# A change to a kernel

A Trainium2 kernel in raw Bass. Each change is traced through the code before it is run; then its result is given, and at the end why.

## The inputs

From the reference program:

~~~python
D_MODEL = 2048
BATCH = 1
SEQ = 256
DEPTH = 2
HEAD_DIM = 128
N_HEADS = D_MODEL // HEAD_DIM
BLOCK = 128
GRID_W = 64
ROW_WIN = 8
COL_WIN = 16
A_HEADS = N_HEADS // 2
B_HEADS = N_HEADS // 2
DIFF_QK_DIM = HEAD_DIM // 2
LAMBDA_INIT = 0.2
C_HEADS = N_HEADS // 2
C_PATTERNS = ((128, 1), (512, 4), (2048, 16))
C_GROUPS = len(C_PATTERNS)
D_HEADS = N_HEADS // 2
D_KV_HEADS = D_HEADS // 4
D_HALF_WINDOW = 128
ROPE_THETA = 500000.0
ROPE_FRACTION = 4
RMS_EPS = 1e-6
NEG_INF = -1e30
EVEN_IN_WIDTHS = (
    A_HEADS * HEAD_DIM, A_HEADS * HEAD_DIM, A_HEADS * HEAD_DIM, A_HEADS * HEAD_DIM,
    B_HEADS * 2 * DIFF_QK_DIM, B_HEADS * 2 * DIFF_QK_DIM, B_HEADS * HEAD_DIM, B_HEADS * HEAD_DIM,
)
EVEN_OUT = A_HEADS * HEAD_DIM + B_HEADS * HEAD_DIM
ODD_OUT = C_HEADS * HEAD_DIM + D_HEADS * HEAD_DIM
kernel_name = "hybrid_natten_diff_dilated_swa_encoder"
_drawn_inputs = setup_inputs
def setup_inputs(seed: int = 0) -> dict:
    key = jax.random.key(seed)
    ks = jax.random.split(key, 16)
    d = D_MODEL
    def nrm(k, shape, scale):
        return jax.random.normal(k, shape, jnp.float32) * scale
    even_in = sum(EVEN_IN_WIDTHS)
    odd_in = sum(ODD_IN_WIDTHS)
    return {
        "x": nrm(ks[0], (BATCH, SEQ, D_MODEL), 1.0),
        "l0_pre_g": 1.0 + nrm(ks[1], (d,), 0.05),
        "l0_w_in": nrm(ks[2], (d, even_in), d ** -0.5),
        "l0_rpb": nrm(ks[3], (A_HEADS, 2 * ROW_WIN - 1, 2 * COL_WIN - 1), 0.5),
        "l0_lam_q1": nrm(ks[4], (DIFF_QK_DIM,), 0.1),
        "l0_lam_k1": nrm(ks[5], (DIFF_QK_DIM,), 0.1),
        "l0_lam_q2": nrm(ks[6], (DIFF_QK_DIM,), 0.1),
        "l0_lam_k2": nrm(ks[7], (DIFF_QK_DIM,), 0.1),
        "l0_subln_g": 1.0 + nrm(ks[8], (HEAD_DIM,), 0.05),
        "l0_w_out": nrm(ks[9], (EVEN_OUT, d), EVEN_OUT ** -0.5),
        "l0_post_g": 1.0 + nrm(ks[10], (d,), 0.05),
        "l1_pre_g": 1.0 + nrm(ks[11], (d,), 0.05),
        "l1_w_in": nrm(ks[12], (d, odd_in), d ** -0.5),
        "l1_sink": nrm(ks[13], (D_HEADS,), 1.0),
        "l1_w_out": nrm(ks[14], (ODD_OUT, d), ODD_OUT ** -0.5),
        "l1_post_g": 1.0 + nrm(ks[15], (d,), 0.05),
    }
def setup_inputs(seed=0):
    import zlib
    import numpy as np
    out = dict(_drawn_inputs(seed))
    spreads = {}
    factors = {'l1_sink': 8.0}
    for name, (base, spread) in spreads.items():
        noise = np.random.default_rng([zlib.crc32(name.encode()), seed]).standard_normal(out[name].shape)
        drawn = base * np.exp(spread * noise) if base else spread * noise
        out[name] = jnp.asarray(drawn.astype(out[name].dtype))
    for name, factor in factors.items():
        out[name] = (out[name] * factor).astype(out[name].dtype)
    return out
~~~

## The kernel

This version passes the check below. Parts that the changes do not touch are left out, as marked.

~~~python
from contextlib import ExitStack
import math
import numpy as np
import concourse.bass as bass
from concourse import mybir
ALU = mybir.AluOpType
ACT = mybir.ActivationFunctionType
AX_X = mybir.AxisListType.X
F32 = mybir.dt.float32
F32R = mybir.dt.float32r
P = 128
SEQ = 256
D_MODEL = 2048
NT = SEQ // P
KT = D_MODEL // P
NB = 512
CK = 4
CHUNKS = KT // CK
HEAD = 128
UH = NB // HEAD
BODY = 3 * CHUNKS
RAW = 4
SPLIT = 3
NEG = -1.0e30
EPS = 1e-6
OUT_BLOCKS = D_MODEL // NB
GRID_W = 64
ROWS = SEQ // GRID_W
RPB_R, RPB_C = 15, 31
# ... lines 30 to 33 left out
CREDITED = ("o_full", "o_taken", "pt_full", "pt_ready", "probs_ready", "unit_done", "o_squared", "roped")
BODIES = (5, 8)
LAYER_CHUNKS = [n * BODY + CHUNKS + OUT_BLOCKS * CHUNKS for n in BODIES]
CHUNK0 = (0, LAYER_CHUNKS[0])
ALL_CHUNKS = sum(LAYER_CHUNKS)
OUT_ORDER = ([(0, c) for c in range(3)] + [(1, c) for c in range(3)] + [(0, 3), (1, 3)]
# ... lines 40 to 57 stand in the diff
class Unit:
    def __init__(self, kind, layer, body, index, step=0, mask=None):
        self.kind, self.layer, self.mask = kind, layer, mask
        self.step = step
        self.body = body + step
        self.index = index + step
        self.heads = 8 if kind == "D" else UH
    def head(self, j):
        return CREDIT + UH * self.index + j
    def plain(self, j):
        return UH * self.index + j - (2 * UH if self.layer else 0)
    def diff(self, j):
# ... lines 70 to 75 stand in the diff
    ("A", 0, 1, 0, 2, None), ("B", 0, 3, 2, 2, None),
    ("W", 1, 1, 4, 2, "mask_w"), ("G", 1, 3, 6, 2, "mask_g1"), ("G", 1, 5, 8, 2, "mask_g2"),
    ("D", 1, 7, 10, 1, "mask_d"),
]
def build(nc, weights, x_turned, x_nat, x_perm, consts, identity, pre_g, post_g, rpb, lam, subln, sink, out):
    with ExitStack() as ctx:
        def sb(name, shape, dt=F32):
            return ctx.enter_context(nc.sbuf_tensor(name, shape, dt))
# ... lines 84 to 86 left out
        raw = sb("raw", [P, RAW, CK * NB])
        w_hi = sb("w_hi", [P, SPLIT, CK * NB], F32R)
        w_lo = sb("w_lo", [P, SPLIT, CK * NB], F32R)
        act_hi = sb("act_hi", [P, KT, SEQ], F32R)
        act_lo = sb("act_lo", [P, KT, SEQ], F32R)
# ... lines 92 to 101 stand in the diff
        cst = sb("cst", [P, CONST_N])
        postg = sb("postg", [P, D_MODEL])
        preg = sb("preg", [P, 2, KT])
        rope_c = sb("rope_c", [P, 256])
        rope_s = sb("rope_s", [P, 256])
        lamv = sb("lamv", [P, 4, 64])
        lamp = sb("lamp", [P, 2, 64])
        lams = sb("lams", [P, 2])
        lame = sb("lame", [P, 2])
        neglam = sb("neglam", [P, 1])
# ... lines 112 to 118 stand in the diff
        var = sb("var", [P, NT])
        warm = sb("warm", [P, 1])
        std = sb("std", [P, NT])
        pre_r = sb("pre_r", [P, NT])
# ... lines 123 to 125 left out
        usum = sb("usum", [P, 16])
# ... lines 127 to 134 left out
        dexp = sb("dexp", [P, 2, 8])
        wexp = sb("wexp", [P, 2, 8])
        wsum = sb("wsum", [P, 8])
        row_sum = sb("row_sum", [P, 32])
# ... lines 139 to 164 stand in the diff
        x_new = [sem(f"x_new{t}") for t in range(NT)]
        landed = [sem(f"landed{i}") for i in range(RAW)]
        bias_in_two = [sem(f"bias_in_two{i}") for i in range(UH)]
        def const(name):
            a, n = CONST_COLS[name]
            return cst[:, a:a + n]
        def loops(eng, layer):
            yield None, 0, 0
            for kind, lay, body, index, count, mask in ATTENTION:
                if lay != layer:
                    continue
                if count == 1:
                    yield Unit(kind, lay, body, index, 0, mask), body, 0
# ... lines 178 to 183 stand in the diff
            def load_x(h):
                sp.dma_start(xT[:, 2 * h:2 * h + 2, :], x_turned[:, 2 * h:2 * h + 2, :]).then_inc(x_in[h], 16)
            for half in range(2):
                load_x(half)
                cols = slice(half * CK * NB // 2, (half + 1) * CK * NB // 2)
                sp.dma_start(raw[:, 0, cols], weights[0][:, cols]).then_inc((S["first_in"], landed[0])[half], 16)
# ... lines 190 to 193 left out
            with sp.Fori(1, ALL_CHUNKS // RAW) as n:
                src = [sp.snap(n * RAW + r) for r in range(RAW)]
                free = [sp.snap(n * RAW + r - RAW + 1) for r in range(RAW)]
                for r in range(RAW):
                    sp.wait_ge(S["lo_ready"], free[r])
                    sp.dma_start(raw[:, r, :], weights[bass.ds(src[r], 1)].rearrange("a p n -> p (a n)")).then_inc(
                        landed[r], 16)
            for t in range(NT):
                for n in range(OUT_BLOCKS):
                    cols = slice(n * NB, (n + 1) * NB)
                    sp.wait_ge(x_new[t], OUT_BLOCKS + n + 1)
                    sp.dma_start(out[t * P:(t + 1) * P, cols], resid[:, t, cols]).then_inc(S["out_sent"], 16)
            sp.wait_ge(S["out_sent"], 16 * NT * OUT_BLOCKS)
        @block.gpsimd
        def _(pool):
            for n, name in enumerate(CREDITED):
# ... lines 210 to 216 stand in the diff
            for h in range(8):
                for t in range(NT):
                    for half in range(2):
                        r = 2 * t + half
                        src = bass.AP(rpb.tensor, h * RPB_R * RPB_C + (7 - r) * RPB_C + 15 - (GRID_W - 1),
                                      [[1, GRID_W], [RPB_C, ROWS], [1, GRID_W]])
# ... lines 223 to 253 stand in the diff
            for layer in range(2):
                for u, _, _ in loops(pool, layer):
                    if u is None or u.kind == "A":
                        continue
                    turns = ((0, NB), (1, NB), (2, 2 * HEAD)) if u.kind == "D" else ((0, NB), (1, NB))
                    for k, (blk, cols) in enumerate(turns):
                        pool.wait_ge(S["proj_ready"], PROJ0[layer] + 3 * u.body - 2 + k)
                        pool.wait_ge(S["roped"], CREDIT + 2 * (u.index - 2) + k)
                        rotate(u, k, blk, cols, HEAD // 2 if layer == 0 else HEAD)
                if layer == 0:
# ... lines 264 to 271 stand in the diff
                if places[0] == (0, 0):
                    pe.wait_ge(S["lo_ready"], g + 1)
                terms = [(kk, t, act_hi, w) for kk, t in places for w in (w_hi, w_lo)]
                terms += [(kk, t, act_lo, w_hi) for kk, t in places]
                for n, (kk, t, a, w) in enumerate(terms):
                    if lower is not None and n == 2 * len(places):
                        pe.wait_ge(S["turn_taken"], lower)
# ... lines 279 to 290 left out
            def first_products(half):
                for a, w, sem_ready, count in ((act_hi, w_hi, ("first_hi", "hi_ready")[half], 1),
# ... lines 293 to 302 left out
            def turn(f, srcs):
                if f >= 2:
                    pe.wait_ge(S["turn_taken"], f - 1)
                for n, src in enumerate(srcs):
                    m = nc.tensor.transpose(bank[f % 2][:, n * P:(n + 1) * P], src, ident[:, :])
                m.then_inc(S["turn_full"], 1)
# ... lines 309 to 318 left out
            def qk_fills(u, fills):
                for f in fills:
                    if u.kind == "D":
                        blk, h0 = ((0, 0), (0, 2), (1, 0), (1, 2), (2, 0))[f]
                        need = (1, 1, 2, 2, 3)[f]
                    else:
                        blk, h0 = ((0, 0), (0, 2), (1, 0), (1, 2))[f]
                        need = (1, 1, 2, 2)[f]
                    if f == 0 and u.kind == "A":
                        pe.wait_ge(S["ident_in"], 16)
                    if f == 0:
                        pe.wait_ge(S["turn_taken"], 16 * u.layer + 8)
                        pe.wait_ge(S["o_taken"], u.head(0))
                    if f >= 2:
                        pe.wait_ge(S["qk_ready"], 4 * u.index + f - 1)
                    if u.kind == "A":
                        pe.wait_ge(S["proj_ready"], PROJ0[0] + 3 * (u.body - 1) + need)
                    else:
                        pe.wait_ge(S["roped"], CREDIT + 2 * (u.index - 2) + need)
                    for n, (h, t) in enumerate(((h0, 0), (h0, 1), (h0 + 1, 0), (h0 + 1, 1))):
                        m = nc.tensor.transpose(bank[f % 2][:, n * P:(n + 1) * P],
# ... lines 340 to 358 stand in the diff
                    pe.wait_ge(S["qk_ready"], 4 * u.index + 4)
                    if j > 0:
                        pe.wait_ge(S["map0_exp"], u.diff(j))
                else:
                    if j > 0:
# ... lines 364 to 372 stand in the diff
                pe.wait_ge(S["probs_ready"], u.head(j) + 1)
                if j > 0:
                    pe.wait_ge(S["o_taken"], u.head(j))
                for t in range(NT):
                    for k in range(1 if u.kind == "G" else NT):
                        w, at = (P, t * P) if u.kind == "G" else (SEQ, k * SEQ + t * P)
                        m = nc.tensor.transpose(X[:, at:at + P], p[:, t * w + k * P:t * w + (k + 1) * P], ident[:, :])
                m.then_inc(S["pt_full"], 1)
            def weigh(u, j):
# ... lines 382 to 385 left out
                for t in range(NT):
                    if u.kind == "G":
                        m = nc.tensor.matmul(X[:, t * P:(t + 1) * P], pT[:, t * P:(t + 1) * P],
                                             unit[:, 2, t, col:col + HEAD], start=True, stop=True)
                    else:
                        for k in range(NT):
                            m = nc.tensor.matmul(X[:, t * P:(t + 1) * P], pT[:, k * SEQ + t * P:k * SEQ + (t + 1) * P],
                                                 unit[:, 2, k, col:col + HEAD], start=(k == 0), stop=(k == NT - 1))
                m.then_inc(S["o_full"], 1)
# ... lines 395 to 405 stand in the diff
                    if u.kind == "B":
                        score_map(u, j, 0)
                    else:
# ... lines 409 to 414 left out
            for layer in range(2):
                if layer == 1:
                    turn_x(1)
                for u, b, i in loops(pe, layer):
                    for h in range(2 * BODY):
                        s, half = divmod(h, 2)
                        blk, c = divmod(s, CHUNKS)
                        if u is None and h < 8:
                            if layer == 1 and 1 <= h <= 6:
                                turn_x(h + 1)
                            pe.wait_ge(S["turn_hi"], 16 * layer + h + 1)
                        attention(u, h)
                        if c == 0 and half == 0:
                            if u is not None:
                                pe.wait_ge(S["proj_ready"], PROJ0[layer] + 3 * (b + i) + blk - 2)
                            elif layer == 1:
                                pe.wait_ge(S["y_scaled"], (3, 4, 2)[blk])
# ... lines 432 to 469 left out
        def _(act):
            def split_hi(at, i=0):
                if at >= ALL_CHUNKS:
                    return
                if at == 0:
                    act.wait_ge(S["first_in"], 16)
                    nc.scalar.activation(w_hi[:, 0, 0:CK * NB // 2], raw[:, 0, 0:CK * NB // 2], ACT.Copy).then_inc(
                        S["first_hi"], 1)
                    act.wait_ge(landed[0], 16)
                    nc.scalar.activation(w_hi[:, 0, CK * NB // 2:], raw[:, 0, CK * NB // 2:], ACT.Copy).then_inc(
# ... lines 480 to 484 left out
                nc.scalar.activation(w_hi[:, at % SPLIT, :], raw[:, at % RAW, :], ACT.Copy).then_inc(S["hi_ready"], 1)
# ... lines 486 to 490 left out
            def exps(u, j):
# ... lines 492 to 494 left out
                if j == 0:
                    act.wait_ge(S["unit_done"], CREDIT + u.index)
# ... lines 497 to 503 left out
                if u.kind == "D":
                    nc.scalar.activation(sinke[:, 2 * j:2 * j + 2], negm[:, 2 * j:2 * j + 2], ACT.Exp,
                                         bias=sinkb[:, j:j + 1]).then_inc(S["sink_ready"], 1)
            def exps_map(u, j, c):
                act.wait_ge(S[f"map{c}_neg"], u.diff(j) + 1)
                act.wait_ge(S["probs_ready"], u.head(j))
                for t in range(NT):
                    m = nc.scalar.activation(scores[:, c, t * SEQ:(t + 1) * SEQ], bank[1 - c][:, t * SEQ:(t + 1) * SEQ],
# ... lines 512 to 520 stand in the diff
                        act.wait_ge(S["o_squared"], CREDIT + u.diff(j))
# ... lines 522 to 528 stand in the diff
                        exps_map(u, j, 0)
                        exps_map(u, j, 1)
                else:
                    for j in u.stages(h, 1):
                        exps(u, j)
                if u.kind == "G" and h == 2 * BODY - 1:
                    act.wait_ge(S["m_diff"], u.index - 5)
                    nc.scalar.activation(wexp[:, :, :], dexp[:, :, :], ACT.Exp).then_inc(S["m_exp"], 1)
            def turned(f, layer):
                if f < 8:
# ... lines 539 to 541 left out
                    m.then_inc(S["turn_hi"], 1)
                    return
                act.wait_ge(S["turn_full"], f + 1 - 8)
                if 16 <= f < 24:
# ... lines 546 to 550 left out
                    m.then_inc(S["turn_hi"], 1)
                    return
                for n in range(2):
                    kt = 2 * (f % 8) + n
                    src, dst = bank[f % 2][:, n * SEQ:(n + 1) * SEQ], act_hi[:, kt, :]
# ... lines 556 to 560 left out
                m.then_inc(S["turn_hi"], 1)
            def pre_squares(layer, t):
                if layer == 1 and t == 0:
                    act.wait_ge(S["gate_done"], CHUNKS)
                    for tile in range(NT):
                        act.wait_ge(x_new[tile], OUT_BLOCKS)
# ... lines 567 to 570 left out
                for n, junk in enumerate((unit_out_flat, unit[:, 2, :, :].rearrange("p t n -> p (t n)"))):
                    src = x_halves[t][n] if layer == 0 else resid[:, t, n * 1024:(n + 1) * 1024]
# ... lines 573 to 581 left out
            for layer in range(2):
# ... lines 583 to 587 left out
                for u, b, i in loops(act, layer):
                    for s in range(BODY):
                        if s in ((5, 8) if u is None else (0, 4, 8)):
                            blk = (2, 0, 1)[s // CHUNKS]
# ... lines 592 to 628 left out
                for s in range(CHUNKS + len(OUT_ORDER)):
# ... lines 630 to 648 left out
                    if s in GATE_SLOTS:
# ... lines 650 to 654 left out
                        src = unit_out_flat if c == 3 else unit[:, c, :, :].rearrange("p t n -> p (t n)")
# ... lines 656 to 665 left out
        def _(dve):
            def split_lo(at, i=0):
                if at >= ALL_CHUNKS:
                    return
                if at == 0:
                    for n, (sem_hi, sem_lo) in enumerate((("first_hi", "first_lo"), ("hi_ready", "lo_ready"))):
                        cols = slice(n * CK * NB // 2, (n + 1) * CK * NB // 2)
                        dve.wait_ge(S[sem_hi], 1)
                        nc.vector.tensor_tensor(w_lo[:, 0, cols], raw[:, 0, cols], w_hi[:, 0, cols].bitcast(F32),
                                                ALU.subtract).then_inc(S[sem_lo], 1)
                    return
                dve.wait_ge(S["hi_ready"], at + BODY * i + 1)
                nc.vector.tensor_tensor(w_lo[:, at % SPLIT, :], raw[:, at % RAW, :],
                                        w_hi[:, at % SPLIT, :].bitcast(F32), ALU.subtract).then_inc(S["lo_ready"], 1)
            def turned(f, layer):
                dve.wait_ge(S["turn_hi"], f + 1)
                if f < 8:
# ... lines 683 to 685 left out
                    m.then_inc(S["turn_taken"], 1)
                    return
                if 16 <= f < 24:
# ... lines 689 to 695 left out
                    m.then_inc(S["turn_taken"], 1)
                    return
                for n in range(2):
                    kt = 2 * (f % 8) + n
                    src, hi, lo = bank[f % 2][:, n * SEQ:(n + 1) * SEQ], act_hi[:, kt, :].bitcast(F32), act_lo[:, kt, :]
                    if layer == 0:
                        m = nc.vector.tensor_tensor(lo.rearrange("p (c b a) -> p c b a", c=4, b=4),
                                                    src.rearrange("p (a b c) -> p c b a", b=4, c=4),
                                                    hi.rearrange("p (c b a) -> p c b a", c=4, b=4), ALU.subtract)
                    else:
# ... lines 706 to 718 stand in the diff
                if u.kind == "A" and j == 0:
                    dve.wait_ge(S["bias_rdy"], UH)
                dve.wait_ge(S["probs_ready"], u.head(j) - 1 if j else u.head(0))
                dst = scores[:, j % 2, 0:NT * w]
                if u.kind == "G":
# ... lines 724 to 726 left out
                else:
                    if u.kind == "A":
                        add = bias_a[:, bass.ds((UH * u.step + j) * NT * SEQ, NT * SEQ)]
                    else:
                        add = const(u.mask)
                    m = nc.vector.scalar_tensor_tensor(dst, Y[:, :], SCALE, add, ALU.mult, ALU.add)
                m.then_inc(S["masked"], 1)
                two = slice(2 * j, 2 * j + 2)
                dve.wait_ge(S["masked"], u.plain(j) + 1)
                nc.vector.reduce_max(rmax[:, two], dst.rearrange("p (t n) -> p t n", t=NT), AX_X).then_inc(S["maxed"], 1)
# ... lines 737 to 740 left out
                else:
                    nc.vector.tensor_scalar(negm[:, two], rmax[:, two], -1.0, None, ALU.mult).then_inc(S["negm_ready"], 1)
            def max_map(u, j, c):
# ... lines 744 to 747 left out
                nc.vector.tensor_scalar(bneg[:, c, :], bmax[:, c, :], -SCALE_B, None, ALU.mult).then_inc(
                    S[f"map{c}_neg"], 1)
            def combine(u, j):
# ... lines 751 to 755 left out
                nc.vector.tensor_scalar(bw[:, :], binv[:, 1, :], neglam[:, 0:1], None, ALU.mult).then_inc(S["b_w"], 1)
                for t in range(NT):
                    sl = slice(t * SEQ, (t + 1) * SEQ)
# ... lines 759 to 763 left out
                for t in range(NT):
                    sl = slice(t * SEQ, (t + 1) * SEQ)
# ... lines 766 to 768 left out
            def take_pT(u, j):
# ... lines 770 to 772 left out
                nc.vector.tensor_copy(pT[:, 0:n], X[:, 0:n]).then_inc(S["pt_ready"], 1)
            def take_out(u, j):
                dve.wait_ge(S["o_full"], u.head(j) + 1)
                src = X[:, 0:NT * HEAD].rearrange("p (t d) -> p t d", t=NT)
                if u.kind == "G":
                    dst = unit_out[:, :, j * HEAD:(j + 1) * HEAD]
                elif u.kind == "D":
                    dst = mix[:, :, 2 * NB + j * HEAD:2 * NB + (j + 1) * HEAD]
                elif u.kind == "W":
                    dst = mix[:, :, bass.ds(NB * u.step + j * HEAD, HEAD)]
                else:
                    dst = mix[:, :, bass.ds(NB * u.index + j * HEAD, HEAD)]
                if u.kind == "B":
                    dve.wait_ge(S["o_squared"], CREDIT + u.diff(j) + 1)
                    nc.vector.tensor_tensor(dst, src, subg[:, :, :], ALU.mult).then_inc(S["o_taken"], 1)
                else:
# ... lines 789 to 795 stand in the diff
                                            1.0, None, ALU.mult).then_inc(S["unit_done"], 1)
                elif u.kind == "D":
                    dve.wait_ge(S["sink_ready"], 8)
                    nc.vector.tensor_tensor(row_sum[:, 16:32], usum[:, :], sinke[:, :], ALU.add).then_inc(S["unit_done"], 1)
                else:
                    n = u.index - 6
                    old_neg = cneg[:, bass.ds(u.step, 1), :].rearrange("p a n -> p (a n)")
                    total = row_sum[:, bass.ds(8 * u.step, 8)]
                    nc.vector.tensor_tensor(newneg[:, :], old_neg, negm[:, 0:8], ALU.min).then_inc(S["m_new"], 1)
                    dve.wait_ge(S["m_new"], n + 1)
                    nc.vector.tensor_tensor(dexp[:, 0, :], newneg[:, :], old_neg, ALU.subtract)
                    nc.vector.tensor_tensor(dexp[:, 1, :], newneg[:, :], negm[:, 0:8], ALU.subtract).then_inc(S["m_diff"], 1)
                    dve.wait_ge(S["m_diff"], n + 1)
                    nc.vector.tensor_scalar(old_neg, newneg[:, :], 1.0, None, ALU.mult)
                    dve.wait_ge(S["m_exp"], n + 1)
                    nc.vector.tensor_tensor(wsum[:, :], usum[:, 0:8], wexp[:, 1, :], ALU.mult)
                    nc.vector.tensor_tensor(total, total, wexp[:, 0, :], ALU.mult).then_inc(S["m_wsum"], 1)
                    dve.wait_ge(S["o_taken"], u.head(UH))
# ... lines 814 to 820 left out
                    m.then_inc(S["m_scaled"], 1)
                    dve.wait_ge(S["m_wsum"], n + 1)
                    nc.vector.tensor_tensor(total, total, wsum[:, :], ALU.add)
                    dve.wait_ge(S["m_scaled"], n + 1)
                    for t in range(NT):
                        old = mix[:, t, bass.ds(NB * u.step, NB)]
                        m = nc.vector.tensor_tensor(old, old, unit_out[:, t, :], ALU.add)
                    m.then_inc(S["unit_done"], 1)
# ... lines 829 to 839 stand in the diff
                if u.kind == "B":
                    for j in u.stages(h, 0):
                        max_map(u, j, 0)
# ... lines 843 to 853 left out
            def gate(layer, c):
                n = CHUNKS * layer + c
                src = unit_out_flat if c == 3 else unit[:, c, :, :].rearrange("p t n -> p (t n)")
# ... lines 857 to 859 left out
                nc.vector.scalar_tensor_tensor(probs_flat, scores_flat, 1.0, src, ALU.add, ALU.mult).then_inc(S["gate_u"], 1)
# ... lines 861 to 870 left out
            def scale_out(layer, n, t):
                dve.wait_ge(S["y_sq"], NT * (OUT_BLOCKS * layer + n) + t + 1)
                return nc.vector.tensor_tensor(mix[:, t, n * NB:(n + 1) * NB], acc[OUT_SET[n]][t][:, :],
                                               postg[:, n * NB:(n + 1) * NB], ALU.mult)
            def post_norm(layer, t):
                count, one = NT * layer + t + 1, slice(t, t + 1)
# ... lines 877 to 883 stand in the diff
                dve.wait_ge(S["y_std"], count)
                nc.vector.reciprocal(post_r[:, one], std[:, one]).then_inc(S["y_rdy"], 1)
            def new_x(layer, t, blocks):
                dve.wait_ge(S["y_rdy"], NT * layer + t + 1)
                if layer == 0:
                    dve.wait_ge(S["resid_in"], 16 * NT)
                for n in blocks:
                    cols = slice(n * NB, (n + 1) * NB)
                    nc.vector.scalar_tensor_tensor(resid[:, t, cols], mix[:, t, cols], post_r[:, t:t + 1],
                                                   resid[:, t, cols], ALU.mult, ALU.add).then_inc(x_new[t], 1)
            def small_things():
                dve.wait_ge(S["vecs_in"], 64)
                lv = lamv[:, :, :].rearrange("p (a b) n -> p a b n", a=2)
# ... lines 897 to 906 stand in the diff
                    split_lo(0)
                turned(16 * layer + 1, layer)
                if layer == 0:
# ... lines 910 to 912 left out
                for u, b, i in loops(dve, layer):
                    for s in range(BODY):
# ... lines 915 to 917 left out
                        if u is None and s == 5:
                            dve.wait_ge(S["pre_sq"], 2 * layer + 2)
                            nc.vector.reduce_sum(ss[:, :], pre_ss[:, :, 0:2], AX_X).then_inc(S["pre_sum"], 1)
                            dve.wait_ge(S["pre_sum"], layer + 1)
                            nc.vector.tensor_scalar(var[:, :], ss[:, :], 1.0 / D_MODEL, EPS, ALU.mult,
                                                    ALU.add).then_inc(S["pre_var"], 1)
                        if u is not None and u.kind != "D":
                            attention(u, 2 * s + 1)
                        if u is None and s == 5:
                            dve.wait_ge(S["pre_std"], layer + 1)
                            nc.vector.reciprocal(pre_r[:, :], std[:, :]).then_inc(S["pre_rdy"], 1)
# ... lines 929 to 935 left out
                        if layer == 0 and u is None and s >= BODY - UH:
# ... lines 937 to 939 left out
                            for g in range(2 * NT * pair, 2 * NT * (pair + 1)):
                                turned_keys, keys = (v[:, g * SEQ:(g + 1) * SEQ].rearrange("p (j k) -> p j k", j=ROWS)
# ... lines 942 to 946 left out
                for s in range(CHUNKS + len(OUT_ORDER)):
# ... lines 948 to 961 left out
                    if s in OUT_SLOTS:
                        n = OUT_SLOTS.index(s)
                        if n == 0:
                            dve.wait_ge(S["postg_in"], 16 * (layer + 1))
                        for t in range(NT):
                            m = scale_out(layer, n, t)
                        m.then_inc(S["y_scaled"], 1)
# ... lines 969 to 983 left out
def constants():
    f = np.float32
    p = np.arange(P)
    made = {}
# ... lines 988 to 990 left out
    made["mask_a"] = np.where(ok, f(0), f(NEG))
    tok = token_order()
    def window(half):
        q = tok.reshape(NT, P).T
        ok = np.abs(q[:, :, None] - tok[None, None]) <= half
        return np.where(ok, f(0), f(NEG)).reshape(P, NT * SEQ)
# ... lines 997 to 1009 stand in the diff
def in_blocks():
    a = [[base + 512 * u for base in (0, 1024, 2048)] for u in range(2)]
    b = [[base + 512 * u for base in (4096, 5120, 6144)] for u in range(2)]
    first = sum(a + b, []) + [3072, 3584, 7168, 7680]
    c = [[base + 1024 * g + 512 * u for base in (0, 3072, 6144)] for g in range(3) for u in range(2)]
    second = sum(c, []) + [10240, 10752, 11264] + [9216, 9728, 11776, 12288]
# ... lines 1016 to 1026 left out
def kernel(**inputs):
# ... lines 1028 to 1030 left out
    order = token_order()
    rows = x["x"].reshape(SEQ, D_MODEL)
# ... lines 1033 to 1056 left out
~~~

## The check

Each version is built for the chip and then run in the instruction-level simulator with its race detector on. The run must end, and the outputs must be finite and agree with the reference within bounds. A version can fail by a data race, a semaphore race, a deadlock, NaN or inf, wrong values, a read of memory that it has not written, or a refusal by the build. The simulator fills memory that was never written with NaN and refuses most reads of bytes that still belong to an earlier tile. The race detector takes semaphore waits and drains, with what follows from them, as order. Queue order serves between TensorE's matmuls and transposes, except in the row-tile case below; on another engine it does not order a compute instruction's write after an earlier compute instruction's read, whatever the distance. It also counts as data races, when nothing orders them, two engines on one PSUM bank and 32-partition quadrant, reads included; two matmuls from different row tiles of one tiling mode into one bank and quadrant; and two Pool instructions in which different Q7 cores both read or both write the same 16 partitions, the cores being counted from each operand's start partition. A wait on an engine's compute instruction covers its earlier compute instructions. Most reads of SBUF or PSUM bytes last written under another tensor's name are refused, padding included.

## Change 1, to the kernel above

~~~diff
--- before.py
+++ after.py
@@ -40,18 +40,19 @@
              + [(2, c) for c in range(4)] + [(3, c) for c in range(4)])
 OUT_SET = (1, 2, 0, 1)
 START = ((0, 0), (1, 0), (0, 1), (1, 1), (2, 0), (2, 1), (3, 0), (3, 1))
-GATE_SLOTS = (0, 1, 2, 4)
-TURN_SLOTS = (2, 3, 4, 6)
+GATE_SLOTS = (0, 1, 3, 5)
+TURN_SLOTS = (2, 4, 5, 7)
 OUT_SLOTS = tuple(CHUNKS + OUT_ORDER.index((n, 3)) + 1 for n in range(OUT_BLOCKS - 1))
 LAST = CHUNKS + len(OUT_ORDER) - 1
 RS_WAITS = {(0, 0): 1, (0, 2): 2, (1, 0): 3}
 HEADS = (16, 48)
 UNITS = (4, 11)
 PROJ0 = (0, 3 * BODIES[0] + 1)
+PARTS = ((0, 0), (0, 1), (1, 0))
 CONST_COLS = {}
 _at = 0
 for _name, _n in (("mask_a", SEQ), ("mask_w", NT * SEQ), ("mask_g1", P), ("mask_g2", P),
-                  ("mask_d", NT * SEQ), ("cos0", 256), ("sin0", 256), ("cos1", 256), ("sin1", 256)):
+                  ("mask_d", NT * SEQ), ("cos0", NT * 16), ("sin0", NT * 16), ("cos1", NT * 32), ("sin1", NT * 32)):
     CONST_COLS[_name] = (_at, _n)
     _at += _n
 CONST_N = _at
@@ -70,6 +71,10 @@
         return UH * self.index + j - 2 * UH
     def at(self, j):
         return 5 + 2 * j if self.kind == "D" else 6 + 4 * j
+    def fills(self, h):
+        if self.kind == "D":
+            return {2: (0, 1), 3: (2, 3), 4: (4,)}.get(h, ())
+        return {2: (0, 1), 4: (2, 3)}.get(h, ())
     def stages(self, h, *offsets):
         return [j for j in range(self.heads) if h - self.at(j) in offsets]
 ATTENTION = [
@@ -92,10 +97,11 @@
         unit = sb("unit", [P, 3, NT, NB])
         mix = sb("mix", [P, NT, D_MODEL])
         resid = sb("resid", [P, NT, D_MODEL])
-        qT = sb("qT", [P, UH * SEQ])
-        kT = sb("kT", [P, UH * SEQ])
+        qT = [sb(f"qT_{part}", [P, UH * SEQ], F32R) for part in ("hi", "lo")]
+        kT = [sb(f"kT_{part}", [P, UH * SEQ], F32R) for part in ("hi", "lo")]
         scores = sb("scores", [P, 2, NT * SEQ])
         probs = sb("probs", [P, 2, NT * SEQ])
+        late_k = sb("late_k", [P, SEQ])
         pT = sb("pT", [P, 2 * SEQ])
         unit_out = sb("unit_out", [P, NT, NB])
         ident = sb("ident", [P, P])
@@ -112,7 +118,6 @@
         subg = sb("subg", [P, NT, HEAD])
         sinkb = sb("sinkb", [P, 8])
         negsink = sb("negsink", [P, 8])
-        sqo = sb("sqo", [P, NB])
         pre_ss = sb("pre_ss", [P, NT, 4])
         y_ss = sb("y_ss", [P, NT, OUT_BLOCKS])
         ss = sb("ss", [P, NT])
@@ -139,26 +144,27 @@
         row_scale = sb("row_scale", [P, 32])
         bstd = sb("bstd", [P, 16])
         xT = resid[:, :, :].rearrange("p t (k n) -> p (t k) n", n=SEQ)
-        x_halves = [[qT[:, :], kT[:, :]],
+        x_halves = [[postg[:, 0:1024], postg[:, 1024:]],
                     [v[:, :, :].rearrange("p a n -> p (a n)") for v in (scores, probs)]]
         bias_in = mix[:, :, :].rearrange("p t n -> p (t n)")
         bias_a = resid[:, :, :].rearrange("p t n -> p (t n)")
         scores_flat = scores[:, :, :].rearrange("p a n -> p (a n)")
         probs_flat = probs[:, :, :].rearrange("p a n -> p (a n)")
         unit_out_flat = unit_out[:, :, :].rearrange("p t n -> p (t n)")
+        g_qT, g_kT = postg[:, 0:UH * SEQ], postg[:, UH * SEQ:]
         acc = [[ctx.enter_context(nc.psum_tensor(f"acc{s}_{t}", [P, NB], F32)) for t in range(NT)]
                for s in range(3)]
         bank = [ctx.enter_context(nc.psum_tensor(f"bank_{n}", [P, NB], F32)) for n in ("x", "y")]
         X, Y = bank
         names = ("ident_in consts_in preg_in vecs_in resid_in postg_in out_sent "
                  "nat_in first_in first_hi first_lo hi_ready lo_ready chunk_used tile_done proj_ready roped rope_a "
-                 "turn_full turn_hi turn_taken qk_full qk_ready "
+                 "turn_full turn_hi turn_taken qk_full qk_hi qk_ready "
                  "s_full masked maxed negm_ready probs_ready sink_ready "
                  "map0_full map1_full map0_max map1_max map0_neg map1_neg map0_exp map1_exp b_inv b_w b_scaled "
                  "pt_full pt_ready o_full o_squared o_taken unit_done "
-                 "m_new m_diff m_exp m_wsum m_rsum m_old m_scaled "
-                 "pre_sq pre_sum pre_var pre_std pre_rdy lam_p lam_s lam_e lam_rdy bias_rdy negsink_rdy "
-                 "y_sq y_scaled y_part y_sum y_var y_std y_rdy "
+                 "m_new m_diff m_exp m_wsum m_scaled "
+                 "pre_sq pre_sum pre_var pre_std pre_rdy lam_p lam_s lam_e bias_rdy "
+                 "y_sq y_scaled y_sum y_var y_std y_rdy "
                  "rs_v rs_s rs_rdy tanh_done gate_u gate_done").split()
         S = {n: sem(n) for n in names}
         x_in = [sem(f"x_in{h}") for h in range(2 * CHUNKS)]
@@ -178,6 +184,12 @@
                 else:
                     with eng.Fori(0, count) as i:
                         yield Unit(kind, lay, body, index, i, mask), body, i
+        def qk_parts(u, f):
+            if u.kind == "G" or u.kind == "D" and f in (2, 3):
+                return None
+            if u.kind == "D" and f == 4:
+                return kT[0][:, 0:SEQ], kT[1][:, 0:SEQ], SEQ
+            return *(v[:, f % 2 * NB:(f % 2 + 1) * NB] for v in (qT, kT)[f // 2]), NB
         block = ctx.enter_context(nc.Block())
         @block.sync
         def _(sp):
@@ -210,7 +222,8 @@
                 pool.memset(credit[:, n:n + 1], 0.0).then_inc(S[name], CREDIT)
             pool.wait_ge(x_in[-1], 16)
             pool.dma_start(cst[:, :], consts).then_inc(S["consts_in"], 16)
-            pool.dma_start(lamv[:, :, :].rearrange("p a b -> p (a b)"), lam.partition_broadcast(P)).then_inc(S["vecs_in"], 16)
+            pool.dma_start(lamv[:, :, :].rearrange("p a b -> p (a b)"), lam.partition_broadcast(P)).then_inc(
+                S["vecs_in"], 16)
             for t in range(NT):
                 pool.dma_start(subg[:, t, :], subln.partition_broadcast(P)).then_inc(S["vecs_in"], 16)
             pool.dma_start(sinkb[:, :], sink.partition_broadcast(P)).then_inc(S["vecs_in"], 16)
@@ -223,31 +236,26 @@
                         at = (h * NT + t) * SEQ
                         pool.dma_start(bias_in[half * 64:half * 64 + 64, at:at + SEQ].rearrange(
                             "p (j k) -> p j k", j=ROWS), src).then_inc(bias_in_two[h // 2], 16)
+            pool.wait_ge(S["pre_sq"], NT)
             pool.dma_start(postg[:, :], post_g[0].partition_broadcast(P)).then_inc(S["postg_in"], 16)
             def rotate(u, k, blk, cols, group):
                 width = group // 4
-                n_groups = NT * cols // group
-                if cols == NB:
-                    v = unit[:, blk, :, :].rearrange("p t (g c) -> p (t g) c", c=group)
-                    view = lambda a: a.rearrange("p (g c) -> p g c", c=width)
-                else:
-                    v = unit[:, blk, :, 0:cols].rearrange("p t (g c) -> p t g c", c=group)
-                    view = lambda a: a.rearrange("p (t g c) -> p t g c", t=NT, c=width)
-                n = n_groups * width
-                cos, sin = const(f"cos{u.layer}"), const(f"sin{u.layer}")
-                if cols != NB:
-                    sl = lambda a: a.rearrange("p (t g c) -> p t g c", t=NT, c=width)[:, :, 0:cols // group, :]
-                    cos, sin = sl(cos), sl(sin)
-                else:
-                    cos, sin = view(cos), view(sin)
-                rc, rs = view(rope_c[:, 0:n]), view(rope_s[:, 0:n])
+                groups = cols // group
+                shape = [P, NT, groups, width]
+                v = unit[:, blk, :, 0:cols].rearrange("p t (g c) -> p t g c", c=group)
+                cos, sin = (const(f"{name}{u.layer}").rearrange("p (t c) -> p t c", t=NT).unsqueeze(2)
+                            for name in ("cos", "sin"))
+                rc, rs = (a[:, 0:NT * groups * width].rearrange("p (t g c) -> p t g c", t=NT, c=width)
+                          for a in (rope_c, rope_s))
                 h = width // 2
-                idx = (slice(None),) * (2 if cols == NB else 3)
+                idx = (slice(None),) * 3
                 first, second, whole = idx + (slice(0, h),), idx + (slice(h, width),), idx + (slice(0, width),)
                 count = 2 * (u.index - 2) + k
-                pool.tensor_tensor(rc, v[whole], cos, ALU.mult).then_inc(S["rope_a"], 1)
-                pool.tensor_tensor(rs[first], v[second], sin[first], ALU.mult).then_inc(S["rope_a"], 1)
-                pool.tensor_tensor(rs[second], v[first], sin[second], ALU.mult).then_inc(S["rope_a"], 1)
+                pool.tensor_tensor(rc, v[whole], cos.to_broadcast(shape), ALU.mult).then_inc(S["rope_a"], 1)
+                pool.tensor_tensor(rs[first], v[second], sin[first].to_broadcast(shape[:3] + [h]),
+                                   ALU.mult).then_inc(S["rope_a"], 1)
+                pool.tensor_tensor(rs[second], v[first], sin[second].to_broadcast(shape[:3] + [h]),
+                                   ALU.mult).then_inc(S["rope_a"], 1)
                 pool.wait_ge(S["rope_a"], 3 * count + 3)
                 pool.tensor_tensor(v[whole], rc, rs, ALU.add).then_inc(S["roped"], 1)
             pool.wait_ge(S["consts_in"], 16)
@@ -264,8 +272,8 @@
                     pool.wait_ge(S["masked"], 2 * UH)
                     for t in range(NT):
                         pool.dma_start(resid[:, t, :], x_perm[t * P:(t + 1) * P, :]).then_inc(S["resid_in"], 16)
-                    pool.wait_ge(S["y_scaled"], OUT_BLOCKS)
-                    pool.dma_start(postg[:, :], post_g[1].partition_broadcast(P)).then_inc(S["postg_in"], 16)
+            pool.wait_ge(S["masked"], UH * 8)
+            pool.dma_start(postg[:, :], post_g[1].partition_broadcast(P)).then_inc(S["postg_in"], 16)
         @block.tensor
         def _(pe):
             def products(g, buf, places, tiles, first, done=None, lower=None):
@@ -340,19 +348,24 @@
                                                 unit[:, blk, t, h * HEAD:(h + 1) * HEAD], ident[:, :])
                     m.then_inc(S["qk_full"], 1)
             def score(u, j):
-                q = qT[:, :] if j < UH else unit_out_flat
-                jq, jk = j % UH, (j // UH if u.kind == "D" else j)
+                jk = j // UH if u.kind == "D" else j
                 pe.wait_ge(S["qk_ready"], 4 * u.index + (5 if u.kind == "D" else 4))
                 if j > 0:
                     pe.wait_ge(S["masked"], u.plain(j))
                 for t in range(NT):
-                    lhs = q[:, jq * SEQ + t * P:jq * SEQ + (t + 1) * P]
+                    keys, cols = ((slice(jk * SEQ + t * P, jk * SEQ + (t + 1) * P), slice(t * P, (t + 1) * P))
+                                  if u.kind == "G" else
+                                  (slice(jk * SEQ, (jk + 1) * SEQ), slice(t * SEQ, (t + 1) * SEQ)))
+                    mine = slice(j % UH * SEQ + t * P, j % UH * SEQ + (t + 1) * P)
                     if u.kind == "G":
-                        m = nc.tensor.matmul(Y[:, t * P:(t + 1) * P], lhs,
-                                             kT[:, jk * SEQ + t * P:jk * SEQ + (t + 1) * P], start=True, stop=True)
-                    else:
-                        m = nc.tensor.matmul(Y[:, t * SEQ:(t + 1) * SEQ], lhs,
-                                             kT[:, jk * SEQ:(jk + 1) * SEQ], start=True, stop=True)
+                        m = nc.tensor.matmul(Y[:, cols], g_qT[:, mine], g_kT[:, keys], start=True, stop=True)
+                        continue
+                    if j >= UH:
+                        m = nc.tensor.matmul(Y[:, cols], unit_out_flat[:, mine], late_k[:, :], start=True, stop=True)
+                        continue
+                    for n, (a, b) in enumerate(PARTS):
+                        m = nc.tensor.matmul(Y[:, cols], qT[a][:, mine], kT[b][:, keys],
+                                             start=(n == 0), stop=(n == len(PARTS) - 1))
                 m.then_inc(S["s_full"], 1)
             def score_map(u, j, c):
                 if c == 0:
@@ -364,9 +377,10 @@
                         pe.wait_ge(S["o_taken"], u.head(j))
                 rows = slice(64 * c, 64 * c + 64)
                 for t in range(NT):
-                    m = nc.tensor.matmul((Y, X)[c][:, t * SEQ:(t + 1) * SEQ],
-                                         qT[rows, j * SEQ + t * P:j * SEQ + (t + 1) * P],
-                                         kT[rows, j * SEQ:(j + 1) * SEQ], start=True, stop=True)
+                    for n, (a, b) in enumerate(PARTS):
+                        m = nc.tensor.matmul((Y, X)[c][:, t * SEQ:(t + 1) * SEQ],
+                                             qT[a][rows, j * SEQ + t * P:j * SEQ + (t + 1) * P],
+                                             kT[b][rows, j * SEQ:(j + 1) * SEQ], start=(n == 0), stop=(n == len(PARTS) - 1))
                 m.then_inc(S[f"map{c}_full"], 1)
             def turn_probs(u, j):
                 p = probs[:, j % 2, :]
@@ -395,11 +409,7 @@
             def attention(u, h):
                 if u is None:
                     return
-                if u.kind == "D":
-                    if h in (2, 3, 4):
-                        qk_fills(u, {2: (0, 1), 3: (2, 3), 4: (4,)}[h])
-                elif h in (2, 4):
-                    qk_fills(u, {2: (0, 1), 4: (2, 3)}[h])
+                qk_fills(u, u.fills(h))
                 for j in u.stages(h, 4):
                     weigh(u, j)
                 for j in u.stages(h, 0):
@@ -512,9 +522,18 @@
                                              ACT.Exp, bias=bneg[:, c, t:t + 1], scale=SCALE_B,
                                              accum_out=bsum[:, c, t:t + 1])
                 m.then_inc(S[f"map{c}_exp"], 1)
+            def take_qk(u, f):
+                parts = qk_parts(u, f)
+                if parts is None:
+                    return
+                act.wait_ge(S["qk_full"], 4 * u.index + f + 1)
+                hi, _, n = parts
+                nc.scalar.activation(hi, bank[f % 2][:, 0:n], ACT.Copy).then_inc(S["qk_hi"], 1)
             def attention(u, h):
                 if u is None:
                     return
+                for f in u.fills(h):
+                    take_qk(u, f)
                 if u.kind == "B":
                     for j in u.stages(h, 4):
                         act.wait_ge(S["o_full"], u.head(j) + 1)
@@ -522,7 +541,7 @@
                         if j == 0:
                             act.wait_ge(S["unit_done"], CREDIT + u.index)
                         for t in range(NT):
-                            m = nc.scalar.activation(sqo[:, t * P:(t + 1) * P], X[:, t * P:(t + 1) * P], ACT.Square,
+                            m = nc.scalar.activation(X[:, (NT + t) * P:(NT + t + 1) * P], X[:, t * P:(t + 1) * P], ACT.Square,
                                                      accum_out=usum[:, 2 * j + t:2 * j + t + 1])
                         m.then_inc(S["o_squared"], 1)
                     for j in u.stages(h, 1):
@@ -706,13 +725,22 @@
                         m = nc.vector.tensor_tensor(lo, src, hi, ALU.subtract)
                 m.then_inc(S["turn_taken"], 1)
             def take_qk(u, f):
-                dve.wait_ge(S["qk_full"], 4 * u.index + f + 1)
-                if u.kind == "D":
-                    dst = (qT[:, 0:NB], qT[:, NB:2 * NB], unit_out_flat[:, 0:NB], unit_out_flat[:, NB:2 * NB],
-                           kT[:, 0:NB])[f]
-                else:
-                    dst = (qT, kT)[f // 2][:, (f % 2) * NB:(f % 2 + 1) * NB]
-                nc.vector.tensor_copy(dst, bank[f % 2][:, :]).then_inc(S["qk_ready"], 1)
+                parts = qk_parts(u, f)
+                if parts is None or f == 4:
+                    if u.kind == "G":
+                        dst, src = (g_qT, g_kT)[f // 2][:, f % 2 * NB:(f % 2 + 1) * NB], bank[f % 2][:, :]
+                    elif f == 4:
+                        dst, src = late_k[:, :], bank[0][:, SEQ:2 * SEQ]
+                    else:
+                        dst, src = unit_out_flat[:, f % 2 * NB:(f % 2 + 1) * NB], bank[f % 2][:, :]
+                    dve.wait_ge(S["qk_full"], 4 * u.index + f + 1)
+                    m = nc.vector.tensor_copy(dst, src)
+                if parts is not None:
+                    hi, lo, n = parts
+                    before = 4 * u.index if u.kind != "D" else 4 * (u.index - 4)
+                    dve.wait_ge(S["qk_hi"], before + (3 if f == 4 else f + 1))
+                    m = nc.vector.tensor_tensor(lo, bank[f % 2][:, 0:n], hi.bitcast(F32), ALU.subtract)
+                m.then_inc(S["qk_ready"], 1)
             def mask_and_max(u, j):
                 w = P if u.kind == "G" else SEQ
                 dve.wait_ge(S["s_full"], u.plain(j) + 1)
@@ -789,7 +817,8 @@
                     nc.vector.tensor_scalar(dst, src, 1.0, None, ALU.mult).then_inc(S["o_taken"], 1)
             def close(u):
                 if u.kind in ("A", "B"):
-                    nc.vector.tensor_scalar(row_sum[:, bass.ds(8 * u.index, 8)], usum[:, 0:8], 1.0, None, ALU.mult).then_inc(S["unit_done"], 1)
+                    nc.vector.tensor_scalar(row_sum[:, bass.ds(8 * u.index, 8)], usum[:, 0:8], 1.0, None,
+                                            ALU.mult).then_inc(S["unit_done"], 1)
                 elif u.kind == "W":
                     nc.vector.tensor_scalar(row_sum[:, bass.ds(8 * u.step, 8)], usum[:, 0:8], 1.0, None, ALU.mult)
                     nc.vector.tensor_scalar(cneg[:, bass.ds(u.step, 1), :], negm[:, 0:8].rearrange("p (a n) -> p a n", a=1),
@@ -829,11 +858,7 @@
             def attention(u, h):
                 if u is None:
                     return
-                if u.kind == "D":
-                    fills = {2: (0, 1), 3: (2, 3), 4: (4,)}.get(h, ())
-                else:
-                    fills = {2: (0, 1), 4: (2, 3)}.get(h, ())
-                for f in fills:
+                for f in u.fills(h):
                     take_qk(u, f)
                 for j in u.stages(h, 4):
                     take_out(u, j)
@@ -877,7 +902,8 @@
                 dve.wait_ge(S["y_sq"], NT * (OUT_BLOCKS * layer + OUT_BLOCKS - 1) + t + 1)
                 nc.vector.reduce_sum(ss[:, one], y_ss[:, t, :], AX_X).then_inc(S["y_sum"], 1)
                 dve.wait_ge(S["y_sum"], count)
-                nc.vector.tensor_scalar(var[:, one], ss[:, one], 1.0 / D_MODEL, EPS, ALU.mult, ALU.add).then_inc(S["y_var"], 1)
+                nc.vector.tensor_scalar(var[:, one], ss[:, one], 1.0 / D_MODEL, EPS, ALU.mult,
+                                        ALU.add).then_inc(S["y_var"], 1)
                 m = scale_out(layer, OUT_BLOCKS - 1, t)
                 if t == NT - 1:
                     m.then_inc(S["y_scaled"], 1)
@@ -897,10 +923,10 @@
                 nc.vector.tensor_tensor(lamp[:, :, :], lv[:, :, 0, :], lv[:, :, 1, :], ALU.mult).then_inc(S["lam_p"], 1)
                 dve.wait_ge(S["lam_p"], 1)
                 nc.vector.reduce_sum(lams[:, :], lamp[:, :, :], AX_X).then_inc(S["lam_s"], 1)
-                nc.vector.tensor_scalar(negsink[:, :], sinkb[:, :], -1.0, None, ALU.mult).then_inc(S["negsink_rdy"], 1)
+                nc.vector.tensor_scalar(negsink[:, :], sinkb[:, :], -1.0, None, ALU.mult)
                 dve.wait_ge(S["lam_e"], 1)
                 nc.vector.scalar_tensor_tensor(neglam[:, :], lame[:, 1:2], -LAMBDA_INIT, lame[:, 0:1], ALU.add,
-                                               ALU.subtract).then_inc(S["lam_rdy"], 1)
+                                               ALU.subtract)
             turned(0, 0)
             for layer in range(2):
                 if layer == 0:
@@ -997,13 +1023,12 @@
     made["mask_w"], made["mask_d"] = window(64), window(128)
     for name, n in (("mask_g1", 64), ("mask_g2", 16)):
         made[name] = np.where(p[:, None] // n == p[None] // n, f(0), f(NEG))
-    for layer, (half, groups, order) in enumerate(((8, 8, np.arange(SEQ)), (16, 4, tok))):
+    for layer, (half, order) in enumerate(((8, np.arange(SEQ)), (16, tok))):
         inv = f(500000.0) ** (-np.arange(half, dtype=f) / f(half))
         ang = order.astype(f)[:, None] * inv.astype(f)[None]
         cos, sin = np.cos(ang).astype(f), np.sin(ang).astype(f)
         for name, tab in (("cos", [cos, cos]), ("sin", [-sin, sin])):
-            tab = np.concatenate(tab, 1).reshape(NT, P, 1, 2 * half).transpose(1, 0, 2, 3)
-            made[f"{name}{layer}"] = np.broadcast_to(tab, (P, NT, groups, 2 * half)).reshape(P, -1)
+            made[f"{name}{layer}"] = np.concatenate(tab, 1).reshape(NT, P, 2 * half).transpose(1, 0, 2).reshape(P, -1)
     return np.ascontiguousarray(np.concatenate([made[n].astype(f) for n in CONST_COLS], 1))
 def token_order():
     return np.arange(SEQ).reshape(16, 4, 4).transpose(2, 1, 0).reshape(-1)
~~~

### Trace

1. Hunks in order.
- Constants: `GATE_SLOTS` and `TURN_SLOTS` move, `PARTS` is added, and the cos/sin columns shrink to 32, 32, 64 and 64.
- `Unit.fills(h)` is added.
- Buffers: `qT` and `kT` become hi/lo pairs in F32R, `late_k` is added and `sqo` goes.
- Aliases: `x_halves[0]` moves onto `postg`; `g_qT` and `g_kT` alias `postg`.
- Semaphores: `qk_hi` is added; `m_rsum`, `m_old`, `lam_rdy`, `negsink_rdy` and `y_part` go.
- `qk_parts` is added.
- Pool: a `pre_sq` wait stands before the first `postg` load, `rotate` uses broadcasts, and the second `postg` load waits on `masked`.
- PE: `score` and `score_map` use three products.
- ACT: `take_qk` is added, and the squares' junk goes into X.
- DVE: `take_qk` is rewritten, some increments are dropped, and lines are rewrapped.
- Host: the tables are narrower.

2. Slots. The gate and turn slots are used in left-out lines (630 to 665 and others), so their inner order cannot be traced. Each tuple still has four distinct, increasing entries.

3. Space. Growth: `qT`/`kT` +8192, `late_k` +1024, `sqo` -2048, `cst` -(1024-192)*4 = -3328; net +3840 bytes per partition.
- Large tensors: raw 32768, w 49152, act 32768, unit 12288, mix and resid 32768, qT/kT 16384, scores and probs 8192, late_k 1024, pT 2048, unit_out 4096, ident 512, cst 6912, postg 8192, preg 128, rope 2048, lamv and lamp 1536, subg 1024. Sum: 211840.
- Printed small tensors add 728, giving 212568 against 212992 (208 KiB).
- 424 bytes remain for the small tensors in left-out lines (`negm`, `rmax`, `cneg`, `sinke`, `credit` and so on). By their visible uses these come to about 400. The sum is too tight to settle, and stays a risk of a build refusal.

4. `x_halves[0]` on `postg`. Could the Pool load overwrite x before ACT has squared it? `pool.wait_ge(S["pre_sq"], NT)` precedes the load. DVE's `pre_sq` wait of `2 * layer + 2` shows one increment per tile, so 2 covers both. ACT needs nothing from Pool's later stream for these squares in the printed lines. Ordered.

5. `g_qT`/`g_kT` on `postg` in layer 1. Layer 0's last `scale_out` reads `postg` and increments `y_scaled` to 4; PE waits for counts up to 4 at the layer-1 projections. The first G fill follows `proj_ready`, `roped` and `qk_full`, on which DVE waits before it writes. The write is therefore after the read.
- The reload waits for `masked >= 32`. `plain(j)` gives A 0..7, W 8..15, G 16..31 and D 32..39, so 32 means that every G score has been read from Y and PE is done with `postg`.
- Does the reload hold up D? Its three rotations come before it in Pool's stream, and D uses other buffers. No cycle.

6. Rotation. Layer 0: width 16, 8 groups, 2*8*16 = 256 columns of `rope_c`. Layer 1: width 32, 4 groups, 256; D's third turn has 2 groups, 128. `unsqueeze(2)` gives [P, 2, 1, w], broadcast to [P, 2, groups, w], and the halves to h. The host table has NT * 2 * half = 32 or 64 columns, matching `CONST_COLS`.

7. Squares into X. ACT reads X columns 0..255 and writes 256..511 in fp32, legal for ScalarE. Does another engine touch X then? DVE's `take_out` for B waits `CREDIT + u.diff(j) + 1` on `o_squared`. PE's next map 1 or transpose waits on `o_taken`. ACT's own earlier read of X in `exps_map` lies before PE's transpose and `weigh`, and ACT waits on `o_full`. Closed.

8. Products. In `score`, t = 0 opens Y[:, 0:256] with start, adds two products and stops; t = 1 then starts in the same bank. The PSUM page of the Trainium skill says a start clears bits over the bank and leaves data. The t = 0 sum is complete by then, so it keeps its value. `score_map` does the same, each map in its own bank.

9. Counts of `qk_hi`. A, B and W units 0..5 make 4 each: 24 before D. G makes none. For D, `before` = 4*(10-4) = 24; f = 0 waits 25, f = 1 waits 26, f = 4 waits 27. ACT issues three for D because `qk_parts` returns None at f = 2 and 3. The counts agree, and D's five `qk_ready` increments meet `4 * u.index + 5`.

10. Ordinary fill, A, f = 0: ACT waits `qk_full >= 1`, copies X into `qT[0]` and increments `qk_hi`. DVE goes straight to `dve.wait_ge(S["qk_hi"], 1)` and only then reads X. PE's f = 2 into X waits for `qk_ready`. One engine at a time on the bank. G and D's f = 2, 3 are read by DVE alone.

11. D, f = 4 (h = 4): which engines read bank X? ACT: `act.wait_ge(S["qk_full"], 45)`, then an activation of `bank[0][:, 0:256]`. DVE takes the first branch, because `parts is None or f == 4` holds: it waits for `qk_full` 45 and runs `nc.vector.tensor_copy(late_k[:, :], bank[0][:, 256:512])`. The wait `qk_hi >= 27` stands after this copy and guards only the subtraction.
- Is the copy ordered against ACT's read otherwise? ACT's `take_qk` waits on nothing from DVE later than the fill, and DVE's copy on nothing from ACT's f = 4. Both are released by the same PE increment.
- The columns are disjoint, but the bank and all four quadrants are the same. The PSUM page of the Trainium skill states that ScalarE and VectorE reads of one bank and quadrant collide even at disjoint columns, and the check counts reads too. This is a conflict that nothing orders.

12. Remaining: `late_k` is written at f = 4 and read by PE after `qk_ready` 45; `jk` = 0 for heads 0..3 and 1 for 4..7 matches `kT[0][:, 0:256]` and `late_k`. The dropped semaphores have no waits in the printed lines; the left-out ones cannot be checked.

13. Weighing. The unordered pair on bank X in D's last fill exists on every run, since both waits are met by one increment. The space sum is a lesser risk that would come earlier, at the build. The forecast is a data race: ACT's hi copy against DVE's `late_k` copy in one PSUM bank.

Verdict before the run: it fails with a data race (chance of passing: 6 in 100).

### Result

The version was refused by the build.

~~~text
AssertionError: ran out of SBUF while allocating tensor dexp (dt.float32[128, 2, 8]); need 64B, have 32B (base=229312, top=229344)
  line 1077, in kernel: build(nc, *args, out)
  line 140, in build: dexp = sb("dexp", [P, 2, 8])
  line 88, in sb: return ctx.enter_context(nc.sbuf_tensor(name, shape, dt))
~~~

## Trying a fix

The build stops at `dexp`: it needs 64 bytes, and base 229312 to top 229344 leaves 32. From `dexp` on, the printed allocations are 64 + 64 + 32 + 128 + 128 + 64 = 480 bytes (`wexp`, `wsum`, `row_sum`, `row_scale` and `bstd` follow), so 448 are missing. Step 3 feared this but could not settle it. The change adds 3840 bytes net, 1024 of them `late_k`. A repair has to free 448 bytes and keep the hi/lo buffers. `lamv` is 4 * 64 fp32, exactly the size of `late_k`; its one printed reader increments `lam_p`, on which DVE waits long before D, so a view of it serves. Step 11's race would show next: D's `f == 4` copy of bank X needs ACT's third D increment, `qk_hi` 27, before it.

~~~diff
--- before.py
+++ after.py
@@ -102,5 +102,4 @@
         scores = sb("scores", [P, 2, NT * SEQ])
         probs = sb("probs", [P, 2, NT * SEQ])
-        late_k = sb("late_k", [P, SEQ])
         pT = sb("pT", [P, 2 * SEQ])
         unit_out = sb("unit_out", [P, NT, NB])
@@ -145,4 +144,5 @@
         bstd = sb("bstd", [P, 16])
         xT = resid[:, :, :].rearrange("p t (k n) -> p (t k) n", n=SEQ)
+        late_k = lamv[:, :, :].rearrange("p a n -> p (a n)")
         x_halves = [[postg[:, 0:1024], postg[:, 1024:]],
                     [v[:, :, :].rearrange("p a n -> p (a n)") for v in (scores, probs)]]
@@ -732,4 +732,5 @@
                     elif f == 4:
                         dst, src = late_k[:, :], bank[0][:, SEQ:2 * SEQ]
+                        dve.wait_ge(S["qk_hi"], 4 * (u.index - 4) + 3)
                     else:
                         dst, src = unit_out_flat[:, f % 2 * NB:(f % 2 + 1) * NB], bank[f % 2][:, :]
~~~

Dropping `late_k` frees 1024 bytes, so the last buffer ends 544 bytes lower than the 480 would have put it, with 576 bytes to spare. The view has one tensor name, and PE reads it only after `qk_ready` 45. The new wait is met by ACT, which needs nothing from DVE's copy, so no cycle arises, and bank X then has one reader at a time. What remains is the unseen: gate slots, dropped semaphores and possible left-out uses of `lamv`. Chance of passing: 84 in 100.

The patched version passed the check.

The pass confirms that the allocations fit and that the patched order suffices; it was not run on a chip. Both faults are cured, with nothing of the change given up, but no run tested the new wait alone. For `f == 4` the later `qk_hi` wait repeats the same count and could go. The forecast's "544 bytes lower" is false: the last buffer ends 1024 lower, and 576 bytes are indeed spare.

## Why change 1 failed

The rule that decides is the allocator's: every tensor must end at or below `top`. It comes from the message, and the sizes come from the code. Before the change the kernel had 3840 bytes less allocated, which protected these lines. In the same way bank X had a single reader in D's last fill, DVE, until the change gave ACT a part of it.

On a chip. The build refuses this version, so no program exists and nothing reaches a chip.

The trace in hindsight. Step 3 had the place but left it as "too tight to settle", and step 13 then ranked a race above a refusal that comes before any run. Its sums of 211840 and 728 are right. It took every tensor at its raw size, and took 212992 as the limit; the message's `top` lies 32 bytes below 224 KiB.

Allocations are likely rounded to 32 bytes (`base` is a multiple of 32 although `neglam` holds 4). Eight printed tensors under 32 bytes (`lams`, `lame`, `neglam`, `ss`, `var`, `warm`, `std`, `pre_r`) then add 200, so fewer than 224 remain. Printed uses of `negm`, `rmax`, `sinke` and `cneg` likely take 64 each, 256 in all, which already overflows.

Step 11's conflict on bank X follows from the code, but no run showed it. The patched version does not have it: the copy into `late_k` follows a wait on `qk_hi`.

To carry over. When a change adds SBUF tensors and the raw total comes within a few hundred bytes of the limit, round each small tensor up to the allocator's unit and size the undeclared ones from their printed uses. Rank a shortage found this way above any race, because the build comes first.
